# A change to a kernel

A Trainium2 kernel in raw Bass. Each change is traced through the code before it is run; then its result is given, and at the end why.

## The inputs

From the reference program:

~~~python
D_MODEL = 1024
BATCH = 1
SEQ = 256
DEPTH = 2
GRID_W = 64
CTX_LEN = 256
CHUNK = 64
GLA_HEADS = 4
GLA_DK = 64
GLA_DV = 128
GLA_GATE_RANK = 16
GLA_GATE_TAU = 16.0
ATT_Q_HEADS = 8
ATT_KV_HEADS = 2
ATT_HEAD_DIM = 64
ATT_GROUP = ATT_Q_HEADS // ATT_KV_HEADS
ROPE_AXIS_DIM = ATT_HEAD_DIM // 2
ROPE_THETA = 10000.0
Q_BLOCK = 128
HGRN_HEADS = 8
HGRN_DF = 128
HGRN_DV = D_MODEL // HGRN_HEADS
D_FF = ((8 * D_MODEL + 3 * 256 - 1) // (3 * 256)) * 256
EVEN_SIZES = (GLA_HEADS * GLA_DK, GLA_HEADS * GLA_DK, GLA_HEADS * GLA_DV, GLA_HEADS * GLA_DV, 2 * GLA_GATE_RANK,
              ATT_Q_HEADS * ATT_HEAD_DIM, ATT_KV_HEADS * ATT_HEAD_DIM, ATT_KV_HEADS * ATT_HEAD_DIM)
ODD_SIZES = (HGRN_HEADS * HGRN_DF,) * 3 + (HGRN_HEADS * HGRN_DV,) * 2
EVEN_MIX = GLA_HEADS * GLA_DV + ATT_Q_HEADS * ATT_HEAD_DIM
ODD_MIX = HGRN_HEADS * HGRN_DV
N_EVEN = (DEPTH + 1) // 2
N_ODD = DEPTH // 2
EPS = 1e-6
ADA_CHUNKS = 6
H_A = 8
Q_LORA = 256
KV_LORA = 128
NOPE_DIM = 64
def setup_inputs(seed=0):
    out = dict(first_inputs(seed))
    for name, value in second_inputs(seed + 1).items():
        if name != "x":
            out[name + "_2"] = value
    return out
def setup_inputs(seed=0):
    import zlib
    import numpy as np
    out = dict(_drawn_inputs(seed))
    spreads = {}
    factors = {'norm_post_mix': 3.748,
     'norm_pre_ffn': 3.39,
     'norm_post_ffn': 4.23,
     'gla_b_gate': 8.0,
     'gla_out_norm': 5.585,
     'att_q_norm': 8.0,
     'att_k_norm': 8.0,
     'hgrn_lower_bounds': 8.0,
     'hgrn_out_norm': 6.597,
     'norm1_g_2': 8.0,
     'norm2_g_2': 6.705,
     'mla_q_norm_g_2': 8.0,
     'mla_w_uq_2': 4.082,
     'mla_kv_norm_g_2': 8.0,
     'mla_qn_g_2': 8.0,
     'mla_kn_g_2': 8.0,
     's5_a_re_f_2': 64.0,
     's5_a_im_f_2': 59.496,
     's5_b_re_f_2': 64.0,
     's5_b_im_f_2': 64.0,
     's5_c_re_f_2': 64.0,
     's5_c_im_f_2': 64.0,
     's5_log_dt_f_2': 64.0,
     's5_a_re_b_2': 64.0,
     's5_a_im_b_2': 59.832,
     's5_b_re_b_2': 64.0,
     's5_b_im_b_2': 64.0,
     's5_c_re_b_2': 64.0,
     's5_c_im_b_2': 64.0,
     's5_log_dt_b_2': 64.0}
    for name, (base, spread) in spreads.items():
        noise = np.random.default_rng([zlib.crc32(name.encode()), seed]).standard_normal(out[name].shape)
        drawn = base * np.exp(spread * noise) if base else spread * noise
        out[name] = jnp.asarray(drawn.astype(out[name].dtype))
    for name, factor in factors.items():
        out[name] = (out[name] * factor).astype(out[name].dtype)
    return out
~~~

## The kernel

This version passes the check below. Parts that the changes do not touch are left out, as marked.

~~~python
from contextlib import ExitStack
import itertools
import math
import numpy as np
import concourse.bass as bass
from concourse import mybir
F32 = mybir.dt.float32
F32R = mybir.dt.float32r
U8 = mybir.dt.uint8
ALU = mybir.AluOpType
ACT = mybir.ActivationFunctionType
AX = mybir.AxisListType
D = 1024
KT = 8
# ... lines 15 to 59 left out
    def then_inc(self, sem, step):
        return self
# ... lines 62 to 80 left out
    def __init__(self, p, name, e, core=None, stage="start"):
        self.p, self.E, self.name, self.e, self.stage = p, p.E, name, e, stage
        self.core = {"seen": {}, "table": None, "turn": {}, "free": {}, "frees": {}} if core is None else core
        self.kind = stage.split(".")[-1]
        self.own = None
    def on(self, stage):
        return type(self)(self.p, self.name, self.e, self.core, stage)
    def sig(self, *key, bank=None):
        name = f"{self.kind}_{self.name}"
        n = self.E.up(name, (self.stage,) + key if key else None, 1)
        self.own = (name, n)
        if self.E.counting:
            self.E.ends[self.stage, self.name] = (name, n)
        if bank is not None:
            self.E.bank[(self.stage,) + key] = bank
        return self.E.sem(name), 1
    def wait_ge(self, *key, of=None):
        key = (of or self.stage,) + key if key else None
        if key is None:
            if self.own is not None:
                self._wait(*self.own)
            return None
        if key in self.E.at or not self.E.counting:
            self._wait(*self.E.at[key])
        return self.p.ps[self.E.bank[key]] if key in self.E.bank else None
# ... lines 106 to 111 left out
        for (stage, _), (name, n) in list(self.E.ends.items()):
# ... lines 113 to 117 left out
class Pe(Engine):
# ... lines 119 to 130 left out
    def take(self, lo=0, hi=8):
        i = lo + self.core["turn"].get((lo, hi), 0) % (hi - lo)
        self.core["turn"][lo, hi] = self.core["turn"].get((lo, hi), 0) + 1
        self.vacant(i)
        return i, self.p.ps[i]
    def vacant(self, i):
        if i in self.core["free"]:
            stage, key = self.core["free"][i]
            self.wait_ge(*key, of=stage)
# ... lines 140 to 155 left out
        return BLANK if self.e is None else self.e.scalar_tensor_tensor(out=out, in0=a, scalar=s, in1=b, op0=op0, op1=op1)
# ... lines 157 to 169 left out
    def act(self, out, a, func, scale=1.0, bias=0.0, accum=None):
        t = TABLES.get(func)
        if t and t != self.core["table"]:
            self.core["table"] = t
            if self.e is not None:
                self.e.preload_act_table_set(t)
        if self.e is None:
            return BLANK
        if accum is None:
            return self.e.activation(out, a, func, bias=bias, scale=scale)
        return self.e.activation(out, a, func, bias=bias, scale=scale, accum_out=accum)
# ... lines 181 to 183 left out
        return self.e.activation(out, a, ACT.Copy) if scale is None else self.e.activation(out, a, ACT.Copy, scale=scale)
# ... lines 185 to 197 left out
def together(*gens):
    gens = list(gens)
    while gens:
        for g in list(gens):
            if next(g, "end") == "end":
                gens.remove(g)
def steps(gen, n):
    return itertools.islice(gen, n)
class Program:
    def __init__(self, nc, ctx, io):
        self.nc, self.ctx, self.io = nc, ctx, io
        self.E = Events(nc, ctx)
        sb = lambda n, shape, dt=F32: ctx.enter_context(nc.sbuf_tensor("sb_" + n, shape, dt))
# ... lines 211 to 232 left out
        self.PS = ctx.enter_context(nc.psum_tensor("ps", [128, 8, 512], F32))
        self.ps = [self.PS[:, i, :] for i in range(8)]
# ... lines 235 to 239 left out
        a, _ = VEC[name]
# ... lines 241 to 246 left out
    def hp(self, k, n):
# ... lines 248 to 273 left out
class Start:
# ... lines 275 to 278 left out
        a, _ = VEC["c"]
# ... lines 280 to 285 left out
    def act(self, act):
        act = act.on(self.name)
        act.wait_ge("vec")
        act.act(self.e, self.src, ACT.Exp, scale=-1.0).then_inc(*act.sig("exp"))
    def dve(self, dve):
# ... lines 291 to 300 left out
        for b, w in itertools.product(range(2), range(2)):
            dve.mul(p.SX[:, b, :, w], src4[:, b, w, :], r4[:, b, w, :]).then_inc(*dve.sig("sx", b, w))
    def pe(self, pe):
        pe.on(self.name).wait_ge("cst")
class Mods:
    def __init__(self, p, n, W, bias, blk, l, pre, post, pre2, post2, pause, bufs, more_bufs=None):
        self.p, self.n = p, n
        self.W, self.blk, self.l, self.pause = p.io[W][l], blk, l, pause
# ... lines 309 to 398 left out
class Norm:
# ... lines 400 to 403 left out
    def pe(self, pe):
        p, n0 = self.p, self.n0
        pe.vacant(6)
        for t in range(KT):
            pe.wait_ge("sq", t)
            i = pe.mm(p.ps[6][:, 0:T - n0], p.c("ones"), p.H[:, t, n0:T], t == 0, t == KT - 1)
        i.then_inc(*pe.sig("sumsq"))
        pe.until(6, "lnsum")
    def act(self, act, meanwhile=None):
        self.head_act(act, meanwhile)
        self.tail_act(act)
    def head_act(self, act, meanwhile=None):
# ... lines 416 to 418 left out
        if meanwhile is not None:
            meanwhile(act)
# ... lines 421 to 423 left out
        act.act(p.RS[:, 0:n], p.RS[:, 0:n], ACT.Exp, scale=-0.5).then_inc(*act.sig("rstd"))
# ... lines 425 to 433 left out
    def dve(self, dve):
        self.dve_head(dve)
        for t in range(KT):
            self.dve_one(dve, t)
            if t % 2 == 0:
                self.dve_shift(dve, t)
# ... lines 440 to 465 left out
    def parts_dve(self, dve):
        p, n0, n = self.p, self.n0, T - self.n0
        for k in range(KT):
            dve.wait_ge("hi", k)
            dve.sub(p.HP[:, 1, k, 0:n], p.H[:, k, n0:T], p.HP[:, 0, k, 0:n].bitcast(F32)).then_inc(*dve.sig("hp", k))
class Resid:
    def __init__(self, p, name, before, Y, n0, j, norm, mods, sq=None):
        self.p, self.name, self.before, self.Y, self.n0, self.j, self.norm, self.mods = p, name, before, Y, n0, j, norm, mods
        self.sq = p.H if sq is None else sq
    def pe(self, pe):
        p, n, pe = self.p, T - self.n0, pe.on(self.name)
        pe.fence(*self.before)
        if self.norm:
            for t in range(KT):
                pe.wait_ge("sq", t)
                i = pe.mm(p.ps[6][:, 0:n], p.c("ones"), self.sq[:, t, 0:n], t == 0, t == KT - 1)
            i.then_inc(*pe.sig("sumsq"))
    def act(self, act):
        p, n, act = self.p, T - self.n0, act.on(self.name)
        act.fence(*self.before)
        if self.norm:
            for t in range(KT):
                act.act(self.sq[:, t, 0:n], self.Y[:, t, :], ACT.Square).then_inc(*act.sig("sq", t))
            act.wait_ge("sumsq")
            act.act(p.RS[:, 0:n], p.ps[6][:, 0:n], ACT.Ln, scale=1.0 / D, bias=p.eps()).then_inc(*act.sig())
            act.wait_ge()
            act.act(p.RS[:, 0:n], p.RS[:, 0:n], ACT.Exp, scale=-0.5).then_inc(*act.sig("rstd"))
# ... lines 493 to 507 left out
class Pieces:
    def __init__(self, p, loads):
        self.p, self.loads, self.list = p, loads, []
        for n, (size, _) in enumerate(loads):
# ... lines 512 to 537 left out
    def act_first(self, act):
        for x in range(3):
            self.act_part(act, x)
    def dve_first(self, dve):
        for x in range(3):
            self.dve_part(dve, x)
    def act_ahead(self, act, first=True):
        if first:
            self.act_first(act)
        for x in range(len(self.list)):
            self.act_part(act, x + 3)
            yield x
    def dve_ahead(self, dve, beside=None, first=True):
        if first:
            self.dve_first(dve)
        for x in range(len(self.list)):
            self.dve_part(dve, x + 3)
            if beside is not None:
                beside.dve(x)
            yield x
def block_load(W, c0):
    view = lambda s: s[:, :].rearrange("p (k n) -> p k n", k=KT)
    return 4096, [(view, W[:, c0:c0 + 512].rearrange("(k p) n -> p k n", p=128))]
# ... lines 561 to 565 left out
def four_pe(p, pe, pieces, x, n, u, cols):
    bs = [pe.take() for _ in range(4)]
    for k in range(KT):
        if k % 2 == 0:
            y = next(pieces)
            pe.wait_ge("w", y)
            w = p.wp(y % 4)
        pe.wait_ge("hp", k)
        for a, (b, ps) in enumerate(bs):
            c = cols(a, k) % 1024
            i = pe.mm3(ps[:, 0:n], [z[:, c:c + 128] for z in w], x(k), k == 0, k == KT - 1)
            if k == KT - 1:
                i.then_inc(*pe.sig("out", u, a, bank=b))
                pe.until(b, "taken", u, a)
        if k % 2 == 1:
            if k < KT - 1:
# ... lines 582 to 589 stand in the diff
            pe.wait_ge("w", y)
            w = p.wp(y % 4)
        c = 512 * (k % 2)
        pe.wait_ge("hp", k)
        for a, (b, ps) in enumerate(bs):
# ... lines 595 to 603 left out
class Down:
    def __init__(self, p, c, kt, n, x, bufs, Y, add):
        self.p, self.c, self.kt, self.n, self.x, self.bufs, self.Y, self.add = p, c, kt, n, x, bufs, Y, add
    def pe(self, pe, pieces):
        p, n, kt, c = self.p, self.n, self.kt, self.c
        for k in range(kt):
            y = next(pieces)
# ... lines 611 to 613 left out
            for t in range(KT):
                if k == 0:
                    pe.vacant(t)
# ... lines 617 to 634 left out
    def act(self, act, ahead, ready):
        for k in range(3):
            self.act_part(act, k, ready)
        for k in range(self.kt):
            next(ahead)
            self.act_part(act, k + 3, ready)
        if not self.add:
            for t in range(1, KT, 2):
                ps = act.wait_ge("sum", self.c, t)
                act.copy(self.Y[:, t, :], ps[:, 0:self.n]).then_inc(*act.sig("y", self.c, t))
# ... lines 645 to 649 left out
    def dve(self, dve, ahead):
        for k in range(3):
            self.dve_part(dve, k)
        for k in range(self.kt):
            next(ahead)
# ... lines 655 to 663 left out
class OutProj:
    def __init__(self, p, n, before, W, MIX, n0, norm, mods):
        self.p, self.name, self.before, self.n0 = p, f"{n}.out", before, n0
        nt = T - n0
        Y = p.room2(0, KT, nt)
        self.pieces = Pieces(p, down_loads(W, 0, KT))
        self.down = Down(p, 0, KT, nt, lambda k: MIX[:, k, :], [p.hp(k, nt) for k in range(KT)], Y, False)
# ... lines 671 to 673 left out
    def pe(self, pe):
        e = pe.on(self.name)
        e.fence(*self.before)
        self.down.pe(e, iter(range(KT)))
        self.resid.pe(pe)
    def act(self, act):
        e = act.on(self.name)
        e.fence(*self.before)
        self.down.act(e, self.pieces.act_ahead(e), lambda *_: None)
        self.resid.act(act)
    def dve(self, dve):
        e = dve.on(self.name)
        e.fence(*self.before)
        self.down.dve(e, self.pieces.dve_ahead(e))
        self.resid.dve(dve)
# ... lines 689 to 691 left out
class Swiglu:
    def __init__(self, p, l, n0, before, mods, prep=None):
        self.p, self.name, self.before, self.n0, self.n, self.prep = p, f"ffn{l}.up", before, n0, T - n0, prep
# ... lines 695 to 711 left out
        self.pieces = Pieces(p, loads)
        self.norm = Norm(p, self.name, n0, 2, 3, mods)
# ... lines 714 to 722 left out
    def pe(self, pe):
        p, n, e = self.p, self.n, pe.on(self.name)
        e.fence(*self.before)
        self.norm.pe(e)
        pieces = iter(range(len(self.pieces.list)))
        for c, (a, b) in enumerate(self.parts):
            for g in range(a // 2, b // 2):
                four_pe(p, e, pieces, lambda k: p.hp(k, n), n, g, lambda t, k: 512 * k + 256 * (t % 2) + 128 * (t // 2))
            self.downs[c].pe(e, pieces)
        self.resid.pe(pe)
    def act(self, act):
# ... lines 734 to 737 left out
        ahead = self.pieces.act_ahead(e)
        for c, (a, b) in enumerate(self.parts):
            for g in range(a // 2, b // 2):
                for _ in range(4):
                    next(ahead)
# ... lines 743 to 747 left out
            self.downs[c].act(e, ahead, lambda e, k, a=a: e.wait_ge("taken", (a + k) // 2, 2 * (k % 2) + 1))
        self.resid.act(act)
    def dve(self, dve):
# ... lines 751 to 756 left out
        ahead = self.pieces.dve_ahead(e, self.prep)
        for c, (a, b) in enumerate(self.parts):
            for g in range(a // 2, b // 2):
                for _ in range(4):
                    next(ahead)
# ... lines 762 to 767 left out
            self.downs[c].dve(e, ahead)
# ... lines 769 to 774 left out
class Squared:
    def __init__(self, p, l, n0, before, mods, prep=None):
        self.p, self.name, self.before, self.n0, self.n, self.prep = p, f"mlp{l}.up", before, n0, T - n0, prep
# ... lines 778 to 791 left out
        self.pieces = Pieces(p, loads)
        self.norm = Norm(p, self.name, n0, 2, 3, mods)
# ... lines 794 to 802 left out
    def pe(self, pe):
        p, n, e = self.p, self.n, pe.on(self.name)
        e.fence(*self.before)
        self.norm.pe(e)
        pieces = iter(range(len(self.pieces.list)))
        for c, (a, b) in enumerate(self.parts):
            for g in range(a // 4, b // 4):
                four_pe(p, e, pieces, lambda k: p.hp(k, n), n, g, lambda t, k: 512 * k + 128 * t)
            self.downs[c].pe(e, pieces)
    def act(self, act):
# ... lines 813 to 816 left out
        ahead = self.pieces.act_ahead(e)
        for c, (a, b) in enumerate(self.parts):
            for g in range(a // 4, b // 4):
                for _ in range(4):
                    next(ahead)
# ... lines 822 to 826 left out
            self.downs[c].act(e, ahead, lambda e, k, a=a: e.wait_ge("squared", a + k))
    def dve(self, dve):
# ... lines 829 to 834 left out
        ahead = self.pieces.dve_ahead(e, self.prep)
        for c, (a, b) in enumerate(self.parts):
            for g in range(a // 4, b // 4):
                for _ in range(4):
                    next(ahead)
            self.downs[c].dve(e, ahead)
# ... lines 841 to 851 left out
class Projections:
    def __init__(self, p, name, W, blocks, mods, outs, rest_load, rest, rest_view, early=False):
        self.p, self.name, self.outs, self.rest, self.early = p, name, outs, rest, early
        self.pieces = Pieces(p, [block_load(W, c0) for c0 in blocks])
        self.norm = Norm(p, name, 0, 0, 0, mods)
# ... lines 857 to 867 left out
    def pe(self, e):
# ... lines 869 to 871 left out
        pieces = iter(range(len(self.pieces.list)))
        for u, (kind, _) in enumerate(self.outs):
            if kind == "tokens":
                tokens4_pe(p, e, pieces, u)
            else:
                four_pe(p, e, pieces, lambda k: p.hp(k, T), T, u, lambda a, k: 512 * k + 128 * a)
        e.wait_ge("rest")
        w = self.rest_w
        for u, (kind, c0, m, po, _) in enumerate(self.rest):
            b, ps = e.take(0, 4)
# ... lines 882 to 889 left out
    def act(self, e):
# ... lines 891 to 894 left out
        ahead = self.pieces.act_ahead(e)
        for u, (kind, outs) in enumerate(self.outs):
            for _ in range(4):
                next(ahead)
# ... lines 899 to 905 left out
    def dve(self, e, beside=()):
# ... lines 907 to 911 left out
        beside = iter(beside)
        for x in self.pieces.dve_ahead(e):
            next(beside, None)
            next(beside, None)
        for _ in beside:
            pass
class Levels:
    def __init__(self, p, tag, before, q, ks, F, c0, nc, scale, heads, bufs, lo, hi, ready):
        self.p, self.tag, self.before, self.q, self.ks, self.F, self.c0, self.nc = p, tag, before, q, ks, F, c0, nc
# ... lines 921 to 923 left out
    def pe(self, pe):
        nc, c0, tag = self.nc, self.c0, self.tag
        self.ready(pe)
        for h, (pb, sz, P, dg) in enumerate(self.heads):
            b, ps = pe.take(self.lo, self.hi)
# ... lines 929 to 934 left out
        for n in range(self.N + 2):
            if 1 <= n <= self.N:
# ... lines 937 to 940 left out
                bs = [pe.take(self.lo, self.hi) for _ in self.heads]
                for c in range(nc):
                    cs = slice(128 * c, 128 * c + 128)
                    for h, (pb, sz, P, dg) in enumerate(self.heads):
                        b, ps = bs[h]
# ... lines 946 to 952 left out
    def act(self, act):
        tag, nz = self.tag, self.N
        for n in range(nz + 2):
            if n < nz:
                E = self.bufs[n % 2][0]
                act.wait_ge("split", tag, n)
                act.act(E, E, ACT.Exp, scale=self.scale).then_inc(*act.sig("E", tag, n))
            yield
# ... lines 961 to 1034 left out
class Across:
    def __init__(self, p, tag, before, q, ks, F, q0, nq, scale, W, Q, heads, chunks, lo, hi):
        self.p, self.tag, self.before, self.q, self.ks, self.F, self.q0, self.nq = p, tag, before, q, ks, F, q0, nq
        self.scale, self.W, self.Q, self.heads, self.chunks, self.lo, self.hi = scale, W, Q, heads, chunks, lo, hi
# ... lines 1039 to 1061 left out
    def keys_act(self, act):
        self.free(act)
        for s in range(2):
            F, w, e = self.F[:, s], self.W[s], self.W[4 + s]
            act.wait_ge("togo", self.tag, s)
            act.act(w, w, ACT.Exp, scale=self.scale).then_inc(*act.sig("wexp", self.tag, s))
            act.act(e, F[:, :, 127 if s == 0 else 0], ACT.Exp, scale=self.scale if s == 0 else -self.scale).then_inc(*act.sig("whole", self.tag, s))
# ... lines 1069 to 1073 left out
    def queries_act(self, act):
        for s in range(2):
            F, e = self.F[:, s, self.q0:self.q0 + self.nq], self.Q[s]
            act.act(e.rearrange("p (c x) -> p c x", c=self.nq), F, ACT.Exp, scale=self.scale if s == 0 else -self.scale).then_inc(*act.sig("qexp", self.tag, s))
# ... lines 1078 to 1090 left out
    def scores_pe(self, pe, h):
# ... lines 1092 to 1095 left out
        for a, part in enumerate(self.groups(h)):
            b, ps = pe.take(self.lo, self.hi)
# ... lines 1098 to 1112 left out
class Readout:
# ... lines 1114 to 1116 left out
    def pe(self, pe):
        pe.wait_ge("osq", self.tag)
        b, ps = pe.take(self.lo, self.hi) if self.hi else (self.lo, self.p.ps[self.lo])
        pe.mm(ps[:, self.sums], self.p.c("ones"), self.tmp[1], True, True).then_inc(*pe.sig("osum", self.tag, bank=b))
        if self.hi:
            pe.until(b, "oln", self.tag)
    def act(self, act, *key):
        self.square(act, *key)
        self.root(act)
    def square(self, act, *key):
        ps = act.wait_ge(*key)
        act.act(self.tmp[1], ps[:, 0:self.n], ACT.Square).then_inc(*act.sig("osq", self.tag))
    def root(self, act):
        r = self.tmp[0]
        ps = act.wait_ge("osum", self.tag)
        act.act(r, ps[:, self.sums], ACT.Ln, scale=1.0 / 128, bias=self.p.eps()).then_inc(*act.sig("oln", self.tag))
        act.wait_ge()
        act.act(r, r, ACT.Exp, scale=-0.5).then_inc(*act.sig("or", self.tag))
    def dve(self, dve, *key):
        ps = dve.wait_ge(*key)
        dve.wait_ge("or", self.tag)
        dve.mul(self.dst, ps[:, 0:self.n], self.tmp[0]).then_inc(*dve.sig("onorm", self.tag))
        dve.wait_ge()
        dve.stt(self.dst, self.dst, self.gain, self.og, ALU.mult, ALU.mult).then_inc(*dve.sig("o", self.tag))
class RmsHeads:
# ... lines 1142 to 1144 left out
    def pe(self, pe):
        K = self.K
        pe.wait_ge("hsq", self.tag)
        b, ps = pe.take(self.lo, self.hi)
        pe.mm(ps[0:K, 0:self.n], self.p.c(self.mat, K, 0, K), self.sq[0:K], True, True).then_inc(*pe.sig("hsum", self.tag, bank=b))
        pe.until(b, "hln", self.tag)
    def square(self, act):
        act.act(self.sq[0:self.K], self.x, ACT.Square).then_inc(*act.sig("hsq", self.tag))
    def root(self, act):
        K = self.K
        ps = act.wait_ge("hsum", self.tag)
        act.act(self.r[0:K], ps[0:K, 0:self.n], ACT.Ln, scale=1.0 / self.dh, bias=self.p.eps(K)).then_inc(*act.sig("hln", self.tag))
        act.wait_ge("hln", self.tag)
        act.act(self.r[0:K], self.r[0:K], ACT.Exp, scale=-0.5).then_inc(*act.sig("hr", self.tag))
    def act(self, act):
        self.square(act)
        self.root(act)
    def dve(self, dve):
        dve.wait_ge("hr", self.tag)
        dve.stt(self.x, self.x, self.gain, self.r[0:self.K], ALU.mult, ALU.mult).then_inc(*dve.sig("hn", self.tag))
class Rope:
# ... lines 1166 to 1168 left out
    def pe(self, pe):
        K = self.K
        b, ps = pe.take(self.lo, self.hi)
        pe.mm(ps[0:K, 0:TC], self.p.c(self.mat, K, 0, K), self.x, True, True).then_inc(*pe.sig("rot", self.tag, bank=b))
        pe.until(b, "rsin", self.tag)
    def dve(self, dve):
        p, K, x = self.p, self.K, self.x
        ps = dve.wait_ge("rot", self.tag)
        dve.wait_ge()
        dve.mul(self.tmp[0:K], ps[0:K, 0:TC], p.c(self.sn, None, 0, K)).then_inc(*dve.sig("rsin", self.tag))
        dve.mul(x, x, p.c(self.cs, None, 0, K)).then_inc(*dve.sig())
        dve.wait_ge()
        dve.add(x, x, self.tmp[0:K]).then_inc(*dve.sig("roped", self.tag))
class Heads:
    def __init__(self, items, make=None):
        self.items, self.make = items, make
        self.at = 0 if make is None else 1
        self.steps = len(items) + 3 + self.at
# ... lines 1187 to 1189 left out
    def pe(self, pe):
        for k in range(self.steps):
# ... lines 1192 to 1201 left out
    def act(self, act):
        for k in range(self.steps):
# ... lines 1204 to 1217 left out
    def dve(self, dve):
        for k in range(self.steps):
# ... lines 1220 to 1229 left out
class Attend:
# ... lines 1231 to 1233 left out
    def turn(self, pe, u, h):
# ... lines 1235 to 1238 left out
        pe.vacant(b)
# ... lines 1240 to 1243 left out
    def values(self, pe, u):
# ... lines 1245 to 1248 left out
        if c == 0:
            pe.vacant(self.vb)
# ... lines 1251 to 1256 left out
    def pe(self, pe):
        p, tag, N = self.p, self.tag, len(self.units)
        for t in range(N + 3):
# ... lines 1260 to 1265 left out
            if t < N:
                heads, nk = self.units[t][0:2]
                for h, (q, k, vv) in enumerate(heads):
                    b = self.sb[h]
                    pe.vacant(b)
# ... lines 1271 to 1274 left out
    def act(self, act):
        p, tag, st, N = self.p, self.tag, self.st, len(self.units)
        for t in range(N + 3):
            if 1 <= t <= N:
# ... lines 1279 to 1283 left out
                for h in range(2):
                    x = 2 * u + h
                    act.act(st["P"][u % 2][:, h, 0:nk], p.ps[self.sb[h]][:, 0:nk], ACT.Exp, scale=self.scale, bias=st["m"][:, x:x + 1],
# ... lines 1287 to 1334 left out
class Even:
    def __init__(self, p, mods, next_mods, before, params):
        self.p, self.mods, self.more, self.before, self.params = p, mods, next_mods, before, params
        io = p.io
        W = io["even_w_in"][0]
# ... lines 1340 to 1374 left out
        self.levels, self.across, self.reads = [], [], []
        for m in range(2):
            ks, qm = [k[:, m, :]] * 2, q[:, m, :]
            heads = [(64 * h, 64, self.diag(sp_, 2048 * h), [k[:, m, :]]) for h in range(2)]
            b1, b2 = (self.levels[-1], self.across[-1]) if m else (None, None)
            self.levels.append(Levels(p, m, b1, qm, ks[0:1], self.F[m], 0, 4, SC, heads, bufs, 0, 2, lambda e: e.wait_ge("B", 1, 1)))
# ... lines 1381 to 1388 left out
        for m, c in itertools.product(range(4), range(4)):
# ... lines 1390 to 1395 left out
        self.mix = ("even.gla", "even.att") + mods.names(1, 2) + next_mods.names(0, 1, 2)
        self.out = OutProj(p, "even", self.mix, io["even_w_out"][0], p.H, 0, True, mods)
# ... lines 1398 to 1400 left out
    def sp(self, sp):
# ... lines 1402 to 1410 left out
        for g in range(12):
            self.more.load(sp, g)
        self.out.sp(sp)
    def late_mods(self, kind, e):
        yield from (self.mods.pe if kind == "pe" else self.mods.act if kind == "act" else self.mods.dve)(e, (1, 2))
        yield from (self.more.pe if kind == "pe" else self.more.act if kind == "act" else self.more.dve)(e)
    def linear_pe(self, pe):
        p, pe = self.p, pe.on("even.gla")
        pe.wait_ge("rest_taken", 0, of="even.in")
        for m, d in itertools.product(range(2), range(2)):
            b, ps = pe.take(0, 2)
# ... lines 1422 to 1424 left out
        for m in range(2):
            yield
            yield from self.levels[m].pe(pe)
# ... lines 1428 to 1430 left out
            for h in range(2):
                hd = 2 * m + h
                b, ps = pe.take(0, 2)
                self.levels[m].done(pe, h)
# ... lines 1435 to 1442 left out
    def linear_act(self, act):
        p, act = self.p, act.on("even.gla")
        for m, d in itertools.product(range(2), range(2)):
# ... lines 1446 to 1452 left out
            act.act(self.aL, self.aL, ACT.Exp, scale=-1.0).then_inc(*act.sig())
# ... lines 1454 to 1457 left out
        for m in range(2):
# ... lines 1459 to 1461 left out
            yield from self.levels[m].act(act)
# ... lines 1463 to 1470 left out
    def linear_dve(self, dve):
        dve = dve.on("even.gla")
        for m, d in itertools.product(range(2), range(2)):
# ... lines 1474 to 1480 left out
        for m in range(2):
# ... lines 1482 to 1484 left out
            yield from self.levels[m].dve(dve)
# ... lines 1486 to 1490 left out
    def linear_pool(self, pool):
        pool = pool.on("even.gla")
        for _ in range(4):
            yield
        for m in range(2):
            at_once(self.across[m].keys_pool(pool))
            yield
            yield from self.levels[m].pool(pool)
# ... lines 1499 to 1513 left out
    def pe(self, pe):
        e = pe.on("even.in")
        e.fence(*self.before)
        self.proj.pe(e)
        pe.fence("even.in")
        together(self.linear_pe(pe), self.softmax_pe(pe), self.late_mods("pe", pe))
        self.out.pe(pe)
    def act(self, act):
        e = act.on("even.in")
        e.fence(*self.before)
        self.proj.act(e)
        act.fence("even.in")
        together(self.linear_act(act), self.softmax_act(act), self.late_mods("act", act))
        self.out.act(act)
    def dve(self, dve):
        e = dve.on("even.in")
        e.fence(*self.before)
        self.proj.dve(e, self.params.tables(dve))
        e.wait_ge("late")
        e.copy(self.p.msk[:, :, :], self.m).then_inc(*e.sig("msk"))
        dve.fence("even.in")
        together(self.linear_dve(dve), self.softmax_dve(dve), self.late_mods("dve", dve))
        self.out.dve(dve)
    def pool(self, pool):
        pool.on("even.in").fence(*self.before)
        pool.fence("even.in")
        together(self.linear_pool(pool))
        self.out.pool(pool)
class Odd:
    def __init__(self, p, mods, next_mods, before):
# ... lines 1544 to 1550 stand in the diff
        self.sets = [dict(q=place(TC), og=place(TC), k=place(2, T), F=place(2, 4, 128)) for _ in range(2)]
        self.sg, self.g = place(T), place(2, T)
        bufs = [(place(2, TC), place(TC), place(TC)) for _ in range(2)]
        PB = place(4 * TC)
        self.PP = PB.rearrange("p (j x) -> p j x", j=4)
# ... lines 1556 to 1561 left out
        self.levels, self.across, self.reads = [], [], []
        for h in range(8):
# ... lines 1564 to 1566 left out
            b1, b2 = (self.levels[-1], self.across[-1]) if h else (None, None)
            ready = lambda e, h=h: self.ready(e, h)
            self.levels.append(Levels(p, h, b1, S["q"], ks, S["F"], 2, 2, 1.0, heads, bufs, 3, 5, ready))
            self.across.append(Across(p, h, b2, S["q"], ks, S["F"], 2, 2, 1.0, WW, QQ, heads, (2, 3), 3, 5))
            self.reads.append(Readout(p, h, S["og"], p.v("hg_n"), MIX[:, h, :], TC, tmp, 6))
        self.out = OutProj(p, "odd", ("odd.in", "odd.proj", "odd.mix") + next_mods.names(0, 1, 2), p.io["odd_w_out"][0], MIX, TC, True, mods)
    def head_load(self, h):
        view = lambda s, a: s[:, :].rearrange("p (k n) -> p k n", k=KT)[:, :, 128 * a:128 * a + 128]
        parts = []
        for a, c in enumerate((0, 4096, 1024, 2048)):
            parts.append((lambda s, a=a: view(s, a), self.W[:, c + 128 * h:c + 128 * h + 128].rearrange("(k p) n -> p k n", p=128)))
        return 4096, parts
    def ready(self, e, h):
        e.wait_ge("F", h, 1, of="odd.proj")
        e.wait_ge("k", h, 1, of="odd.proj")
    def sp(self, sp):
        e = sp.on("odd.in")
        g = iter(range(12))
        for n in range(10):
            for _ in range((0, 0, 0, 1, 0, 1, 2, 1, 2, 2)[n]):
                self.more.load(sp, next(g))
# ... lines 1588 to 1590 left out
        for m in g:
            self.more.load(sp, m)
        self.out.sp(sp)
    def bounds_dve(self, e):
        l4 = self.p.v("lb", 0, 32).rearrange("p (a h) -> p a h", h=8).rearrange("p (d l) h -> p d l h", l=2)
        e4, p4 = (x.rearrange("p (d l) h -> p d l h", l=2) for x in (self.ex, self.pr))
        e.tt(self.mx, l4[:, :, 0, :], l4[:, :, 1, :], ALU.max).then_inc(*e.sig())
        e.wait_ge()
# ... lines 1599 to 1604 stand in the diff
        e.recip(self.mx, self.mx).then_inc(*e.sig())
        e.wait_ge()
        for l in range(2):
            e.mul(p4[:, :, l, :], e4[:, :, l, :], self.mx).then_inc(*e.sig())
        e.wait_ge()
        e.ts(p4[:, :, 1, :], p4[:, :, 1, :], 2.0 ** -60, ALU.max).then_inc(*e.sig("lb"))
    def project_pe(self, pe, h):
        p, e = self.p, pe.on("odd.in")
        banks, done = (0, 5, 1, 2), (("q", h), ("og", h), ("sb", h, 0), ("sb", h, 1))
# ... lines 1614 to 1620 stand in the diff
            for a, b in enumerate(banks):
                w = [z[:, c + 128 * a:c + 128 * a + 128] for z in p.wp(y % 4)]
                if a < 2:
                    i = e.mm3(p.ps[b][:, 0:TC], w, [z[:, TC:T] for z in x], k == 0, k == KT - 1)
                else:
                    i = e.mm3(p.ps[b], w, x, k == 0, k == KT - 1)
                if k == KT - 1:
                    i.then_inc(*e.sig("made", h, a, bank=b))
                    e.core["free"][b] = ("odd.proj", done[a])
            if k % 2 == 1:
                if k < KT - 1:
                    i.then_inc(*e.sig("used", y))
# ... lines 1633 to 1638 stand in the diff
            if k % 2 == 1:
                next(ahead)
            yield
        if h:
            e.wait_ge("og", h - 1)
        for a in range(2):
            ps = e.wait_ge("made", h, a, of="odd.in")
            e.act(self.sg[:, TC * a:TC * a + TC], ps[:, 0:TC], ACT.Sigmoid).then_inc(*e.sig("sg", h, a))
        for d in range(2):
            ps = e.wait_ge("made", h, 2 + d, of="odd.in")
            if h:
                e.wait_ge("F", h - 1, d)
            e.act(self.g[:, d, :], ps[:, :], ACT.Sigmoid).then_inc(*e.sig("sf", h, d))
            if h >= 2:
                e.wait_ge("o", h - 2, of="odd.mix")
            e.act(S["k"][:, d, :], ps[:, :], ACT.Sigmoid, scale=-1.0).then_inc(*e.sig("sb", h, d))
        yield
# ... lines 1656 to 1661 stand in the diff
            if k % 2 == 1:
                next(ahead)
            yield
        e.wait_ge("lb", of="odd.in")
        for d in range(2):
# ... lines 1667 to 1674 left out
        if h >= 2:
            e.wait_ge("o", h - 2, of="odd.mix")
        for a, name in enumerate(("q", "og")):
            ps = e.wait_ge("made", h, a, of="odd.in")
            e.wait_ge("sg", h, a)
            e.mul(S[name], ps[:, 0:TC], self.sg[:, TC * a:TC * a + TC]).then_inc(*e.sig(name, h))
        yield
# ... lines 1682 to 1687 stand in the diff
        self.across[h].scores_pe(e, 0)
        yield
        b, ps = e.take(6, 7)
        self.levels[h].done(e, 0)
        self.across[h].crossed(e, 0)
# ... lines 1693 to 1697 left out
    def mix_act(self, act, h):
        e = act.on("odd.mix")
        yield from self.levels[h].act(e)
        self.across[h].scores_act(e, 0, lambda J, I: self.PP[:, J, 128 * (I - 2):128 * (I - 2) + 128])
        yield
    def cross_act(self, act, h):
        e = act.on("odd.mix")
        yield
        yield
        self.across[h].keys_act(e)
        yield
        yield
        self.across[h].queries_act(e)
    def cross_dve(self, dve, h):
        e = dve.on("odd.mix")
        yield
        yield from self.across[h].keys_dve(e)
        yield
        self.across[h].queries_dve(e)
    def cross_pool(self, pool, h):
        e = pool.on("odd.mix")
# ... lines 1719 to 1721 left out
    def read_pe(self, pe, h):
        yield
        yield
        if h >= 0:
            self.reads[h].pe(pe.on("odd.mix"))
    def read_act(self, act, h):
        e = act.on("odd.mix")
# ... lines 1729 to 1737 left out
    def read_dve(self, dve, h):
        for _ in range(4):
            yield
        if h >= 0:
            self.reads[h].dve(dve.on("odd.mix"), "values", h, 0)
    def pe(self, pe):
# ... lines 1744 to 1795 stand in the diff
        pool.on("odd.in").fence(*self.before)
        for h in range(8):
            together(self.levels[h].pool(pool.on("odd.mix")), self.cross_pool(pool, h))
        self.out.pool(pool)
class MlaHeads:
    def __init__(self, mla, half):
# ... lines 1802 to 1804 left out
    def pe(self, e, n):
# ... lines 1806 to 1809 left out
        b, ps = e.take(3, 4)
# ... lines 1811 to 1817 left out
    def act(self, e, n):
        h, x, y = self.which(n)
        if self.half and n < 2:
            self.mla.attends[0].done(e)
        ps = e.wait_ge("made", h, y)
        dst = self.mla.KH[0:64, x, :] if y else self.mla.QH[0:96, x, :]
        e.copy(dst, ps[0:64 if y else 96, :]).then_inc(*e.sig("head", h, y))
    def dve(self, e, n):
        h, x, y = self.which(n)
        if y:
            if self.half and n < 2:
                self.mla.attends[0].done(e)
            e.copy(self.mla.KH[64:96, x, :], self.mla.kr[64:96, :]).then_inc(*e.sig("krope", h))
# ... lines 1831 to 1835 left out
class Mla:
    def __init__(self, p, mods, next_mods, before):
        self.p, self.mods, self.more, self.before = p, mods, next_mods, before
        io = p.io
        W = io["w_in_2"][0]
# ... lines 1841 to 1867 left out
        for half in range(2):
# ... lines 1869 to 1877 left out
            for m, c in itertools.product(range(2), range(4)):
# ... lines 1879 to 1892 left out
    def sp(self, sp):
# ... lines 1894 to 1905 left out
        for g in range(12):
            self.more.load(sp, g)
        self.out.sp(sp)
    def latent_pe(self, pe):
        p, e = self.p, pe.on("mla.lat")
        b, ps = e.take(3, 5)
# ... lines 1912 to 1920 left out
        for j in range(4):
            b, ps = e.take(3, 5)
# ... lines 1923 to 1930 left out
    def latent_act(self, act):
# ... lines 1932 to 1935 left out
        ps = e.wait_ge("cqsum", 1)
        e.act(p.RS[:, :], ps[:, :], ACT.Ln, scale=1.0 / 256, bias=p.eps()).then_inc(*e.sig("cqln"))
        e.wait_ge("cqln")
        e.act(p.RS[:, :], p.RS[:, :], ACT.Exp, scale=-0.5).then_inc(*e.sig("cqr"))
# ... lines 1940 to 1960 left out
    def retention_pe(self, pe):
# ... lines 1962 to 1966 left out
        for m in range(4):
            ob, ops = e.take(2, 3)
            for hh in range(2):
                h, hb = 2 * m + hh, 64 * hh
                yield
                for J in range(4):
                    a0 = 0 if J < 2 else TC
                    b, ps = e.take(0, 2)
# ... lines 1975 to 1983 left out
            b, ps = e.take(0, 2)
# ... lines 1985 to 1987 left out
            b, ps = e.take(0, 2)
# ... lines 1989 to 1992 left out
    def retention_act(self, act):
        p, e = self.p, act.on("mla.ret")
        y, w1, eq, num, den, lgm = (self.lg[:, j, :] for j in range(6))
        e.act(y, p.v("lgf", 0, 16), ACT.Exp, scale=math.log(2.0)).then_inc(*e.sig("lgexp"))
        e.wait_ge("w1")
        e.act(num, w1, ACT.Ln).then_inc(*e.sig("lgln"))
        for _ in self.ropes:
            yield
        e.wait_ge("lg")
        for m in range(4):
            for hh in range(2):
# ... lines 2004 to 2006 left out
                e.act(self.F, p.c("distF"), ACT.Exp, scale=lgm[:, h:h + 1]).then_inc(*e.sig())
                e.act(self.Rv, p.c("distR"), ACT.Exp, scale=lgm[:, 8 + h:9 + h]).then_inc(*e.sig("decay", h))
# ... lines 2009 to 2011 left out
            if m:
                e.wait_ge("mix", m - 1)
# ... lines 2014 to 2019 left out
            e.act(self.r, self.r, ACT.Exp, scale=-0.5).then_inc(*e.sig("rr", m))
            yield
    def retention_dve(self, dve):
# ... lines 2023 to 2041 left out
        for m in range(4):
# ... lines 2043 to 2058 left out
            e.mul(p.H[:, 4 + m, :], self.o, self.rg[:, m, :]).then_inc(*e.sig("mix", m))
# ... lines 2060 to 2081 left out
    def pe(self, pe):
        e = pe.on("mla.in")
        e.fence(*self.before)
        self.proj.pe(e)
        pe.fence("mla.in")
        together(self.latent_pe(pe), self.retention_pe(pe), self.more.pe(pe))
        self.out.pe(pe)
    def act(self, act):
        e = act.on("mla.in")
        e.fence(*self.before)
        e.wait_ge("x")
        self.proj.act(e)
        act.fence("mla.in")
        together(self.latent_act(act), self.retention_act(act), self.more.act(act))
        self.out.act(act)
    def dve(self, dve):
        e = dve.on("mla.in")
        e.fence(*self.before)
        e.wait_ge("x")
        self.proj.dve(e)
        dve.fence("mla.in")
        together(self.latent_dve(dve), self.retention_dve(dve), self.more.dve(dve))
        self.out.dve(dve)
    def pool(self, pool):
        pool.on("mla.in").fence(*self.before)
        pool.fence("mla.in")
        together(self.retention_pool(pool))
# ... lines 2109 to 2123 left out
    for _ in gen:
        pass
class S5Params:
# ... lines 2127 to 2133 left out
        self.W, self.CA, self.P = dram("w", 4, 128, 4096), dram("ca", 4, 128, 5120), dram("p", 4, 128, 4096)
# ... lines 2135 to 2153 left out
    def act(self, act):
        e = act.on("params.prep")
        e.wait_ge("ldt")
        e.act(self.dt, self.ldt[:, 2], ACT.Exp).then_inc(*e.sig("dt"))
        e.wait_ge("re")
        e.act(self.mag, self.re, ACT.Exp).then_inc(*e.sig("mag"))
        e.act(self.out[:, :, 512:544], self.re, ACT.Exp, scale=4.0).then_inc(*e.sig("r4"))
# ... lines 2161 to 2220 left out
    def tables(self, dve):
# ... lines 2222 to 2225 left out
        for tab, levels in ((self.TC, 4), (self.TA, 3)):
# ... lines 2227 to 2229 left out
            for lv in range(levels):
# ... lines 2231 to 2250 left out
class S5Prepare:
# ... lines 2252 to 2261 left out
    def steps(self, what):
        return 1 if what == "R0" else 3
# ... lines 2264 to 2274 left out
        self.pieces = pieces
# ... lines 2276 to 2320 left out
        self.pieces = pieces
# ... lines 2322 to 2324 left out
    def dve(self, x):
        while self.dve_done < self.due(x):
            self.dve_done += 1
            next(self.dve_work)
# ... lines 2329 to 2375 left out
class S5:
# ... lines 2377 to 2380 left out
        self.p, self.mods, self.before, self.params = p, mods, before, params
        self.norm = Norm(p, "s5.in", 0, 0, 0, mods)
# ... lines 2383 to 2390 left out
        self.W, self.W3 = p.slots[0][:, 0:3072], [p.slots[0][:, 3072:4096], place(1024)]
# ... lines 2392 to 2406 left out
    def sp(self, sp):
# ... lines 2408 to 2449 left out
        W = io["s5_w_glu_2"][0]
# ... lines 2451 to 2475 left out
    def inputs_pe(self, e, u):
# ... lines 2477 to 2481 left out
        for i in range(2):
            bs = [e.take(4 * i, 4 * i + 4) for j in range(4)]
# ... lines 2484 to 2675 left out
        self.start, self.mods, self.norm, self.params = Start(p), mods, even.proj.norm, params
# ... lines 2677 to 2682 left out
    def pe(self, pe):
        self.start.pe(pe)
        self.norm.pe(pe.on(self.norm.stage))
        together(self.mods.pe(pe, (0,)))
    def act(self, act):
        self.start.act(act)
        self.params.act(act)
        act.on(Start.name).wait_ge("x")
        self.norm.head_act(act.on(self.norm.stage))
        together(self.mods.act(act, (0,)))
    def dve(self, dve):
        self.start.dve(dve)
        self.params.dve(dve)
        dve.on(Start.name).wait_ge("x")
        self.norm.early_dve(dve.on(self.norm.stage))
        together(self.mods.dve(dve, (0,)))
# ... lines 2699 to 2702 left out
        self.p, self.before = p, before
# ... lines 2704 to 2892 left out
~~~

## The check

Each version is built for the chip and then run in the instruction-level simulator with its race detector on. The run must end, and the outputs must be finite and agree with the reference within bounds. A version can fail by a data race, a semaphore race, a deadlock, NaN or inf, wrong values, a read of memory that it has not written, or a refusal by the build. The simulator fills memory that was never written with NaN and refuses most reads of bytes that still belong to an earlier tile.

## Change 1, to the kernel above

~~~diff
--- before.py
+++ after.py
@@ -582,8 +582,10 @@
                 i.then_inc(*pe.sig("used", y))
             else:
                 pe.E.at[pe.stage, "used", y] = pe.E.at[pe.stage, "out", u, 3]
-def tokens4_pe(p, pe, pieces, u):
-    bs = [pe.take() for _ in range(4)]
+def tokens4_pe(p, pe, pieces, u, banks=None):
+    bs = [pe.take() for _ in range(4)] if banks is None else [(b, p.ps[b]) for b in banks]
+    for b in banks or ():
+        pe.vacant(b)
     for k in range(KT):
         if k % 2 == 0:
             y = next(pieces)
@@ -1544,7 +1546,7 @@
         self.p, self.mods, self.more, self.before = p, mods, next_mods, before
         W = self.W = p.io["odd_w_in"][0]
         self.norm = Norm(p, "odd.in", 0, 0, 0, mods)
-        self.pieces = Pieces(p, [block_load(W, 3072), block_load(W, 3584)] + [self.head_load(h) for h in range(8)])
+        self.pieces = Pieces(p, [self.head_load(0), block_load(W, 3072), block_load(W, 3584)] + [self.head_load(h) for h in range(1, 8)])
         self.V = p.H[:, :, :].rearrange("p h (j x) -> p h j x", j=4)
         place = Place(p.room, 8192, p.NW - 4096)
         self.ex, self.pr, self.mx = place(4, 8), place(4, 8), place(2, 8)
@@ -1599,6 +1601,7 @@
         for l in range(2):
             i = e.sub(e4[:, :, l, :], l4[:, :, l, :], self.mx)
         i.then_inc(*e.sig("lbmax"))
+        self.pieces.dve_first(e)
         e.wait_ge("lbexp")
         e.add(self.mx, e4[:, :, 0, :], e4[:, :, 1, :]).then_inc(*e.sig())
         e.wait_ge()
@@ -1614,7 +1617,7 @@
         for b in banks:
             e.vacant(b)
         for k in range(KT):
-            y = 8 + 4 * h + k // 2
+            y = (8 + 4 * h if h else 0) + k // 2
             e.wait_ge("w", y)
             c = 512 * (k % 2)
             x = [p.HP[:, z, k, :] for z in range(2)]
@@ -1633,6 +1636,8 @@
                 else:
                     e.E.at[e.stage, "used", y] = e.E.at[e.stage, "made", h, 3]
             yield
+        for _ in range(3):
+            yield
     def project_act(self, act, ahead, h):
         e, S = act.on("odd.proj"), self.sets[h % 2]
         for k in range(KT):
@@ -1656,6 +1661,8 @@
         e.wait_ge("gate", h, 0)
         e.wait_ge("gate", h, 1)
         e.act(self.g, self.g, ACT.Ln).then_inc(*e.sig("ln", h))
+        yield
+        yield
     def project_dve(self, dve, ahead, h):
         p, e, S = self.p, dve.on("odd.proj"), self.sets[h % 2]
         for k in range(KT):
@@ -1682,6 +1689,7 @@
         e.wait_ge("ln", h)
         for d in range(2):
             cumsum_dve(p, e, S["F"][:, d], d, self.g[:, d, :]).then_inc(*e.sig("F", h, d))
+        yield
     def mix_pe(self, pe, h):
         e = pe.on("odd.mix")
         yield from self.levels[h].pe(e)
@@ -1744,52 +1752,53 @@
         e = pe.on("odd.in")
         e.fence(*self.before)
         self.norm.pe(e)
-        pieces = iter(range(8))
+        together(steps(self.project_pe(pe, 0), KT))
         for u in range(2):
-            tokens4_pe(self.p, e, pieces, u)
-        more = self.more.pe(pe)
-        together(self.project_pe(pe, 0))
+            tokens4_pe(self.p, e, iter(range(4 + 4 * u, 8 + 4 * u)), u, ((3, 4, 6, 7), (0, 1, 2, 5))[u])
         e.vacant(7)
+        more, ahead = self.more.pe(pe), itertools.chain(*[self.project_pe(pe, h) for h in range(1, 8)])
+        together(steps(ahead, 3))
         for h in range(8):
-            together(self.mix_pe(pe, h), self.read_pe(pe, h - 1), *([self.project_pe(pe, h + 1)] if h < 7 else []), steps(more, 11))
+            together(self.mix_pe(pe, h), self.read_pe(pe, h - 1), steps(ahead, 11), steps(more, 11))
         together(self.read_pe(pe, 7), more)
         self.out.pe(pe)
     def act(self, act):
         e = act.on("odd.in")
         e.fence(*self.before)
-        self.norm.act(e, self.pieces.act_first)
+        def meanwhile(e):
+            self.pieces.act_first(e)
+            e.wait_ge("lbmax")
+            e.act(self.ex, self.ex, ACT.Exp).then_inc(*e.sig("lbexp"))
+        self.norm.act(e, meanwhile)
         self.norm.parts_act(e)
-        ahead = self.pieces.act_ahead(e, False)
+        pieces = self.pieces.act_ahead(e, False)
+        together(self.project_act(act, pieces, 0))
         for u in range(2):
             for _ in range(4):
-                next(ahead)
+                next(pieces)
             for a in range(4):
                 ps = e.wait_ge("out", u, a)
                 e.copy(self.V[:, 4 * u:4 * u + 4, a, :], ps[:, :].rearrange("p (h x) -> p h x", h=4)).then_inc(*e.sig("taken", u, a))
-        e.wait_ge("lbmax")
-        e.act(self.ex, self.ex, ACT.Exp).then_inc(*e.sig("lbexp"))
-        more = self.more.act(act)
-        together(self.project_act(act, ahead, 0))
+        more, ahead = self.more.act(act), itertools.chain(*[self.project_act(act, pieces, h) for h in range(1, 8)])
+        together(steps(ahead, 3))
         for h in range(8):
-            together(self.mix_act(act, h), self.cross_act(act, h), self.read_act(act, h - 1),
-                     *([self.project_act(act, ahead, h + 1)] if h < 7 else []), steps(more, 11))
+            together(self.mix_act(act, h), self.cross_act(act, h), self.read_act(act, h - 1), steps(ahead, 11), steps(more, 11))
         together(self.read_act(act, 7), more)
         self.out.act(act)
     def dve(self, dve):
         e = dve.on("odd.in")
         e.fence(*self.before)
-        self.pieces.dve_first(e)
+        self.bounds_dve(e)
         self.norm.dve(e)
         self.norm.parts_dve(e)
-        ahead = self.pieces.dve_ahead(e, None, False)
+        pieces = self.pieces.dve_ahead(e, None, False)
+        together(self.project_dve(dve, pieces, 0))
         for _ in range(8):
-            next(ahead)
-        self.bounds_dve(e)
-        more = self.more.dve(dve)
-        together(self.project_dve(dve, ahead, 0))
+            next(pieces)
+        more, ahead = self.more.dve(dve), itertools.chain(*[self.project_dve(dve, pieces, h) for h in range(1, 8)])
+        together(steps(ahead, 3))
         for h in range(8):
-            together(self.levels[h].dve(dve.on("odd.mix")), self.cross_dve(dve, h), self.read_dve(dve, h - 1),
-                     *([self.project_dve(dve, ahead, h + 1)] if h < 7 else []), steps(more, 11))
+            together(self.levels[h].dve(dve.on("odd.mix")), self.cross_dve(dve, h), self.read_dve(dve, h - 1), steps(ahead, 11), steps(more, 11))
         together(self.read_dve(dve, 7), more)
         self.out.dve(dve)
     def pool(self, pool):
~~~

### Trace

1. The diff, hunk by hunk.
 - `tokens4_pe` gains `banks`: fixed banks, each with `pe.vacant(b)`.
 - `Odd.pieces`: head 0 becomes load 0, and the value blocks become loads 1 and 2.
 - `bounds_dve`: `self.pieces.dve_first(e)` goes in between `lbmax` and `lbexp`.
 - `project_pe`: `y` is 0..3 for h = 0 and 8+4h after that; three yields are added.
 - `project_act` gains two yields, `project_dve` one.
 - `Odd.pe/act/dve`: head 0 is projected before the tokens. Heads 1 to 7 become one chain, three steps early and then 11 steps a trip. The `ex` Exp moves into the norm's `meanwhile`, and the bounds move to the front of DVE.

2. Piece numbers. There are ten loads of four pieces (size 4096 each). Load 0 gives pieces 0..3, used by head 0. `iter(range(4 + 4 * u, 8 + 4 * u))` gives 4..7 and 8..11 for the blocks. Head 1 has y = 12..15 and head 7 has 36..39. All 40 are covered once. ACT and DVE each call `next` 4 + 8 + 7·4 = 40 times, which matches `len(self.list)`.

3. Could head 0 wait for a piece that is never prepared? `act_first` and `dve_first` make 0..2, and k = 1 makes piece 3. k = 3, 5, 7 make 4, 5, 6 in the slots (`y % 4`) of 0, 1, 2, which PE has used by then. After the project, ACT makes 7..10 and waits for `out` of u = 0. PE needs 4..7 for that, all made earlier on ACT. Then 11..14 follow, and u = 1 needs 8..11. Part 14 reuses the slot of 10, which PE can consume without 14. No cycle arises here.

4. Start of the stage. DVE runs max, sub, `lbmax`, then `dve_first`, then `e.wait_ge("lbexp")`. ACT runs the norm's Squares, then `act_first`, `e.wait_ge("lbmax")`, Exp. `lbmax` is issued on DVE before DVE needs any of ACT's pieces, so the two do not cross. The norm's DVE work comes after bounds, and PE's `sumsq` printed lines wait for `sq` only. The `add` into `self.mx` is a WAR against the subs; `lbexp` comes after ACT's wait for `lbmax`, which the last sub raises on the FIFO Vector queue. The next empty `e.wait_ge()` follows the add's own `e.sig()`, so the signals inside `dve_first` do not disturb it. `ex` has its DVE write before ACT's Exp. What lies under `place(4, 8)` earlier in the stage is left out; the DVE fence precedes it.

5. Banks. `project_pe(0)` takes 0, 5, 1, 2 with `e.vacant(b)` and records `("odd.proj", done[a])`. Tokens u = 0 take 3, 4, 6, 7; bank 6 was recorded with `lnsum` by the norm. Tokens u = 1 take 0, 1, 2, 5 and `pe.vacant(b)` waits for `q`, `og`, `sb` of head 0. Is `sb` enough for bank 1, which ACT reads twice? Both sigmoids of that bank are on ACT, `sb` the second, and that queue is FIFO. Is `q` enough for bank 0, which ACT also reads? The multiply waits for `sg`. Head 1 then calls vacant again. Where tokens record `taken` is left out of the print; `e.vacant(7)` follows the tokens as it did before. Eight `take()` turns are gone, and eight mod 8 is zero, so later turns are unchanged.

6. `V` aliases `p.H`. ACT's copies wait for `out`, whose matmuls wait for `hp` of every k. `hp` is the last printed DVE read of H in the parts. The project of head 0 reads `p.HP`, not H, so the order swap leaves V's writes safe.

7. Yields. PE: 8 + 3 = 11. ACT: 8, one after `sb`, two after Ln: 11. DVE: 8, one after `q`/`og`, one at the end, plus whatever stands in lines 1667 to 1674; one yield there gives 11. `steps(project_pe(pe, 0), KT)` stops after the eighth body, so k = 7 is issued. The chain has 77 steps and 3 + 88 are offered; `islice` on an ended chain simply ends.

8. Middle trip h = 3, rounds counted from 0. The chain does head 4 k = 3..7 in rounds 0..4. ACT's sigmoids fall in round 5, Ln in 6. DVE's gate falls in 5, `q`/`og` in 6, cumsum in 7 (with 11 steps). Head 5 k = 0..2 comes in rounds 8..10. ACT in round 5 waits for `o` of head 2, which `read_dve` issues in round 4 after `or`. `read_pe` issues `osum` in round 2. The round of ACT's root is in lines 1729 to 1737, left out; `read_act` stands before the chain in `together`, so a root up to round 5 still precedes the wait.
 PE in round 8 waits for `q` of head 4 (DVE round 6) and `sb` (ACT round 5). Both are issued from earlier rounds and need `made` from PE round 4. This closes.

9. Buffers over the early start. Head h+2's first three steps only write PSUM 0, 5, 1, 2 and weight slots. Mix uses 3, 4 and 6, and `more` follows `e.vacant(7)`. `sets[h % 2]` is rewritten only after `o` of h−2; F's cumsum follows that wait on the same DVE. `g` waits for `F` of h−1, and `sg` for `og` of h−1. Mix h needs `F` and `k` of h, signalled in trip h−1. The last trip, h = 7, has no chain left.

10. SP queue. Loads 3 to 9 keep their heads, so `(0, 0, 0, 1, 0, 1, 2, 1, 2, 2)` still stands before the same pieces. Load h+4 is first wanted at k = 3 of head h+1, formerly round 3, now round 0. The mods have then had 11h steps instead of about 11h + 3. In trip 5, load 9 stands behind nine mod loads. Whether the ninth must wait for a buffer freed later depends on the number of buffers and steps, which is left out; no printed line shows a cycle.

11. Weighing. No fault is shown by the printed lines. The riskiest new access is tokens u = 1 writing the banks that head 0's readers are draining, closed by `pe.vacant(b)` on the recorded keys. The remaining risk is a deadlock from unprinted step counts or the mod loads. The forecast is that the version passes.

Verdict before the run: it passes the check (chance of passing: 77 in 100).

### Result

The version failed with a data race.

~~~text
RaceCondition: Single-core race (core 0)
WRITE(sb_HP) without proper synchronization with prior op READ(sb_HP) which is PE instruction #2936, but this WRITE is only synchronized with PE instructions through #2924.
Prior Instruction I-7827 :  PE Matmult out=[dt.float32@ps_set+1024:[[4096, 128], [1, 512]]] in=[dt.float32r@sb_HP_set:[[8192, 128], [1, 512]], dt.float32r@sb_WP_set+1408:[[8192, 128], [1, 128]]] start_tensor_calc=False stop_tensor_calc=False tile_size=(128, 128) tile_position=(0, 0) 
Current Instruction I-2163 : ACT Activation out=[dt.float32r@sb_HP_set:[[8192, 128], [1, 512]]] in=[dt.float32@sb_H_set:[[4096, 128], [1, 512]], 0, 1, 0] func=ActivationFunctionType.Copy  update:S[in_act]++1
~~~

## Trying a fix

The message sets a PE read of `HP` (PE #2936) against an ACT Copy of `H` into `HP` that updates `in_act`: the `hi` copy of `odd.in`, k = 0. The read writes PSUM at +1024, which is bank 2, with a weight offset ending in 384 = 128·3: a = 3 of `project_pe`. Four banks of three matmuls are twelve, and 2924 + 12 = 2936, so 2924 is likely the norm's last `sumsq` matmul. Head 0 thus read `HP` before the norm's parts were written. `project_pe` waits for `w` but never for `hp`; it relied on the tokens, whose `pe.wait_ge("hp", k)` came first on the queue. Moving `project_pe(pe, 0)` ahead of them exposed this. The repair must supply `hp` for each k, before the matmuls; the shared loop keeps the new order. `four_pe` and `tokens4_pe` already have it.

~~~diff
--- before.py
+++ after.py
@@ -1620,4 +1620,5 @@
             y = (8 + 4 * h if h else 0) + k // 2
             e.wait_ge("w", y)
+            e.wait_ge("hp", k)
             c = 512 * (k % 2)
             x = [p.HP[:, z, k, :] for z in range(2)]
~~~

`hp` of k is raised by DVE after its wait for `hi` of k, so one wait covers both halves of `HP`. ACT and DVE issue all parts before head 0's projection, and the norm's `sumsq` precedes it on PE, so no cycle arises. Later heads wait for counts already reached. The remaining risk is a second fault from the reordering, such as a buffer in the room or a left-out step count, that this race hid. Chance of passing: 84 in 100.

The patched version passed the check.

The pass confirms that the missing `hp` wait was the fault and that this run meets no second one; the patched version was not run on a chip. The patch cures: head 0 stays first, and no part of the change is given up. For later heads the wait is already met. The message's weight offset does not end in 384: it is 1408 = 1024 + 384, and its remainder of 384 = 128·3 still gives a = 3. Three matmuls per bank and the `hi` copy's stage rest on left-out lines. No other printed place needs mending.

## Why change 1 failed

A weight wait orders the weights, not an operand that is written after them. Pieces 0 to 2 are prepared by `act_first` and `dve_first`, ahead of `parts_act` and `parts_dve`, so the matmuls of k = 0 to 5 had no wait that ordered them after HP's writers. Before the change, the token matmuls' waits covered head 0. The rule comes from the code and the run; the Trainium skill's overview adds that engines run in parallel and synchronize only through semaphores, so a chip could multiply old HP contents; not run.

The trace in hindsight. Step 3 holds in what it says, but it asked only "Could head 0 wait for a piece that is never prepared?" It tested the weight wait against deadlock and never asked who had written the other operand. Step 6 came closest: "The project of head 0 reads `p.HP`, not H". It used that to clear `V`, although it had just named `hp` as the wait behind the token matmuls, and did not ask whether head 0 still had that wait after being moved ahead of them.

The print showed that it had not: the `project_pe` hunk goes from `e.wait_ge("w", y)` to the slices of `p.HP` with no other wait between. Step 4 had already placed `dve_first` before the norm's DVE work, which shows that `w` for pieces 0 to 2 says nothing about HP.

Step 11 was therefore false in saying "No fault is shown by the printed lines", and the access it called the riskiest, tokens u = 1 on head 0's banks, was not the one that failed. It ranked a deadlock as the remaining risk; the patched version, which leaves the step counts and loads as they were, ended and passed.

To carry over. When a change moves one consumer ahead of another on the same engine, list the waits of the other one that used to stand ahead of it, and check that the moved code is still ordered after the writers of each operand, not only of its weights, by a wait of its own or by one that still comes earlier on the queue.
